# A change to a kernel

A Trainium2 kernel in Tile. Each change is traced through the code before it is run; then its result is given, and at the end why.

## The inputs

From the reference program:

~~~python
D_MODEL = 1024
BATCH = 1
SEQ = 512
DEPTH = 2
GRID_W = 64
CTX_LEN = 256
NORM_EPS = 1e-6
ROPE_THETA = 10000.0
RET_HEADS = 4
RET_DK = 128
RET_DV = 256
RET_CHUNK = 128
SWA_HEADS = 16
SWA_KV_HEADS = 2
SWA_HD = 64
WINDOW = 128
GA_HEADS = 8
GA_KV_HEADS = 2
GA_HD = 128
Q_BLOCK = 128
N_EXPERTS = 16
N_GROUPS = 4
EXPERTS_PER_GROUP = N_EXPERTS // N_GROUPS
TOP_K = 2
D_EXPERT = 512
MOE_BLOCK = 128
RET_QK = RET_HEADS * RET_DK
RET_V = RET_HEADS * RET_DV
SWA_Q = SWA_HEADS * SWA_HD
SWA_KV = SWA_KV_HEADS * SWA_HD
GA_Q = GA_HEADS * GA_HD
GA_KV = GA_KV_HEADS * GA_HD
SPLITS = (RET_QK, RET_QK, RET_V, RET_V, SWA_Q, SWA_KV, SWA_KV, GA_Q, GA_KV, GA_KV, D_MODEL, D_MODEL, D_MODEL)
D_IN = 2 * RET_QK + 2 * RET_V + SWA_Q + 2 * SWA_KV + GA_Q + 2 * GA_KV + 3 * D_MODEL
kernel_name = 'hybrid_retention_swa_gqa_moe_dit'
_drawn_inputs = setup_inputs
def setup_inputs(seed: int = 0) -> dict:
    key = jax.random.key(seed)
    ks = jax.random.split(key, 24)
    f32 = jnp.float32
    nrm = jax.random.normal
    def w(k, shape, fan_in, scale=1.0):
        return nrm(k, shape, f32) * (scale * fan_in ** -0.5)
    def gain(k, shape):
        return 1.0 + 0.02 * nrm(k, shape, f32)
    decay0 = jnp.log(2.0 ** (5.0 + jnp.arange(RET_HEADS, dtype=f32)) - 1.0)
    return {
        'x': nrm(ks[0], (BATCH, SEQ, D_MODEL), f32),
        'c': nrm(ks[1], (BATCH, D_MODEL), f32),
        'ctx': nrm(ks[2], (BATCH, CTX_LEN, D_MODEL), f32),
        'c_ctx': nrm(ks[3], (D_MODEL,), f32),
        'w_mod': w(ks[4], (DEPTH, D_MODEL, 6 * D_MODEL), D_MODEL, 0.5),
        'b_mod': 0.01 * nrm(ks[5], (DEPTH, 6 * D_MODEL), f32),
        'g_norm1': gain(ks[6], (DEPTH, D_MODEL)),
        'g_norm2': gain(ks[7], (DEPTH, D_MODEL)),
        'w_in': w(ks[8], (DEPTH, D_MODEL, D_IN), D_MODEL),
        'ret_decay_logit': decay0 + 0.1 * nrm(ks[9], (DEPTH, 2, RET_HEADS), f32),
        'swa_sink': 0.5 * nrm(ks[10], (DEPTH, SWA_HEADS), f32),
        'g_qnorm': gain(ks[11], (DEPTH, GA_HD)),
        'g_knorm': gain(ks[12], (DEPTH, GA_HD)),
        'w_br_ret': w(ks[13], (DEPTH, RET_V, D_MODEL), RET_V),
        'w_br_swa': w(ks[14], (DEPTH, SWA_Q, D_MODEL), SWA_Q),
        'w_br_ga': w(ks[15], (DEPTH, GA_Q, D_MODEL), GA_Q),
        'w_out': w(ks[16], (DEPTH, D_MODEL, D_MODEL), D_MODEL),
        'w_router': w(ks[17], (D_MODEL, N_EXPERTS), D_MODEL),
        'b_router': 0.01 * nrm(ks[18], (N_EXPERTS,), f32),
        'w_gate': w(ks[19], (DEPTH, N_EXPERTS, D_MODEL, D_EXPERT), D_MODEL),
        'w_up': w(ks[20], (DEPTH, N_EXPERTS, D_MODEL, D_EXPERT), D_MODEL),
        'w_down': w(ks[21], (DEPTH, N_EXPERTS, D_EXPERT, D_MODEL), D_EXPERT),
        'g_final': gain(ks[22], (D_MODEL,)),
    }
def setup_inputs(seed=0):
    import zlib
    import numpy as np
    out = dict(_drawn_inputs(seed))
    spreads = {}
    factors = {'g_norm1': 2.807, 'swa_sink': 64.0, 'g_qnorm': 5.292, 'g_knorm': 8.0, 'g_final': 7.955}
    for name, (base, spread) in spreads.items():
        noise = np.random.default_rng([zlib.crc32(name.encode()), seed]).standard_normal(out[name].shape)
        drawn = base * np.exp(spread * noise) if base else spread * noise
        out[name] = __import__('jax').numpy.asarray(drawn.astype(out[name].dtype))
    for name, factor in factors.items():
        out[name] = (out[name] * factor).astype(out[name].dtype)
    return out
~~~

## The kernel

This version passes the check below. Parts that the changes do not touch are left out, as marked.

~~~python
import math
from contextlib import ExitStack
import concourse.bass as bass
import concourse.tile as tile
from concourse import mybir
from concourse._compat import with_exitstack
F32 = mybir.dt.float32
F32R = mybir.dt.float32r
BF16 = mybir.dt.bfloat16
I32 = mybir.dt.int32
AF = mybir.ActivationFunctionType
OP = mybir.AluOpType
AX = mybir.AxisListType
D = 1024
NIMG, NCTX = 4, 2
NE = 16
EPS = 1e-6
BIG = 1 << 20
RAWB = 4
# ... lines 20 to 26 stand in the diff
    def __init__(self):
        self.raw = self.h = self.l = self.raw_pool = self.part_pool = None
class Weights:
    def __init__(self, nc, specs):
        self.nc, self.specs = nc, specs
        self.loaded = self.made = self.taken = 0
        self.chunks = {}
        self.live = {}
        self.limit = self.stop = len(specs)
        self.owed = None
    def set_pools(self, phase, raw, parts, next_raw, next_parts):
        self.phase = phase
        self.pools = {"raw": raw, "parts": parts, "next_raw": next_raw, "next_parts": next_parts}
        self.load()
    def _room(self, what, i, n):
        kind, phase = self.specs[i][1:]
        for p, tag, cap in self.pools[what if phase == self.phase else "next_" + what]:
            if self.live.get(id(p), 0) + n <= cap:
                self.live[id(p)] = self.live.get(id(p), 0) + n
                return p, tag
        return None
    def load(self):
        while self.loaded < min(self.limit, len(self.specs)):
            i = self.loaded
            ap, kind, phase = self.specs[i]
            if callable(ap):
                ap = ap()
                if ap is None:
                    return
            at = self._room("raw", i, 1)
            if at is None:
                return
            c = self.chunks[i] = Chunk()
            c.raw_pool = at[0]
            c.raw = at[0].tile([128, 1024], F32, tag=at[1], name=f"raw{i}")
            self.nc.sync.dma_start(c.raw, ap)
            self.loaded += 1
    def make(self):
        i = self.made
        if i >= min(self.stop, len(self.specs)):
            return False
        self.load()
        if i >= self.loaded:
            return False
        kind = self.specs[i][1]
        c = self.chunks[i]
        if kind != "raw":
            at = self._room("parts", i, 2)
            if at is None:
                return False
            c.part_pool = at[0]
            c.h = at[0].tile([128, 1024], F32R, tag=at[1], name=f"wh{i}")
            c.l = at[0].tile([128, 1024], F32R, tag=at[1], name=f"wl{i}")
            self.nc.scalar.copy(c.h, c.raw)
            self.low()
            self.owed = c, kind
        self.made += 1
        return True
    def low(self):
        if self.owed:
            c, kind = self.owed
            self.owed = None
            self.nc.vector.tensor_tensor(c.l, c.raw, c.h.bitcast(F32), op=OP.subtract)
            if kind == "split":
                self.free_raw(c)
    def pump(self, n=1, ahead=64):
        for _ in range(n):
# ... lines 94 to 96 left out
    def get(self):
# ... lines 98 to 102 left out
        if self.owed and self.owed[0] is c:
# ... lines 104 to 109 left out
    def free(self, c):
        if c.part_pool is None:
# ... lines 112 to 115 left out
def tile_dit(ctx, tc, a, out):
# ... lines 117 to 119 left out
    const = ctx.enter_context(tc.tile_pool(name="const", bufs=1))
    raw_p = ctx.enter_context(tc.tile_pool(name="raw", bufs=RAWB))
    pool0 = ctx.enter_context(tc.tile_pool(name="pool0", bufs=PG0))
    dram = ctx.enter_context(tc.tile_pool(name="dram", bufs=1, space=bass.MemoryType.DRAM))
    psum = ctx.enter_context(tc.tile_pool(name="psum", bufs=2, space=PSUM))
# ... lines 125 to 130 left out
    def small(shape, dtype, name, bufs=1):
        return const.tile(shape, dtype, tag=name, name=name, bufs=bufs)
# ... lines 133 to 140 left out
    def split(h, l, src):
        nc.scalar.copy(h, src)
        nc.vector.tensor_tensor(l, src, h.bitcast(F32), op=OP.subtract)
    BLK = ["A0", "A1", "S0", "S1", "R0", "R1", "R2", "R3", "U0", "U1", "Gr0", "Gr1", "Gs0", "Gs1", "Ga0", "Ga1"]
    WIN = {b: i for i, b in enumerate(["AK"] + BLK)}
    modd = {l: dram.tile([2, 6, D], F32, name=f"modd{l}") for l in range(2)}
# ... lines 147 to 152 left out
    xa = {l: dram.tile([6, 128, D], F32, name=f"xa{l}") for l in range(2)}
    xb = {0: dram.tile([6, 128, D], F32, name="xb0")}
    h2d = {l: dram.tile([(6 - 2 * l) * 128, D], F32, name=f"h2d{l}") for l in range(2)}
    yd = {l: dram.tile([2 * (6 - 2 * l) * 128, D], F32, name=f"yd{l}") for l in range(2)}
    tabd = {l: dram.tile([768 * NE, 4], I32, name=f"tabd{l}") for l in range(2)}
# ... lines 158 to 164 left out
    def moe_plan(l):
        seq = [("G", 0)]
        for s in range(NE):
            seq.append(("U", s))
            both = [("G", s + 1), ("D", s)] if s + 1 < NE else [("D", s)]
# ... lines 170 to 176 left out
        total, slots = 4 * len(mod_blocks(l)), 3 * nm * 2
# ... lines 178 to 186 left out
    def w_of(l, what, e, c):
        w = a[{"G": "w_gate", "U": "w_up", "D": "w_down"}[what]][l]
        return w[e, c] if isinstance(e, int) else w[bass.ds(e, 1), c].rearrange("o p n -> (o p) n")
    def w_src(l, what, s, c):
        if fixed(l, s) is not None:
# ... lines 192 to 196 left out
    for kind, l, b in plan:
        how, ph = "split", 2 * l
        if kind == "br":
# ... lines 200 to 202 left out
            for m in range(6 if l == 0 else 4):
                specs.append((o_src(l, b, m), how, ph))
                for n in range(2):
                    if m == 0:
                        specs += [(a["w_br"][l, b, n][c], how, ph) for c in range(4)]
                    for _ in range(share.pop(0)):
# ... lines 209 to 225 left out
    def layer_rows(l):
# ... lines 227 to 243 left out
        nc.vector.tensor_tensor(sp[:, 1, :], sink, sinkr[:, :, 0].bitcast(F32), op=OP.subtract)
# ... lines 245 to 281 left out
    wr = small([128, 8, NE], F32, "wr")
    br = small([128, NE], F32, "br")
# ... lines 284 to 293 left out
    nc.vector.tensor_tensor(scT[:, :, 32:34], sc0, scT[:, :, 0:2].bitcast(F32), op=OP.subtract)
# ... lines 295 to 301 left out
    def late_consts():
        for t, n in ((c128, "c128"), (s128, "s128"), (c64, "c64"), (s64, "s64"), (wr, "w_router")):
            nc.sync.dma_start(t, a[n])
        nc.sync.dma_start(br, bc(a["b_router"], NE))
# ... lines 306 to 332 left out
    def mod_gen(l, n, pool, tag):
        v, half = divmod(n, 2)
        def two(name):
            t = pool.tile([2, 1024], F32, tag=tag, name=f"{name}{l}_{n}")
# ... lines 337 to 359 left out
        def fin():
# ... lines 361 to 364 left out
            if g is not None:
# ... lines 366 to 380 left out
    def mod_row(pool, tag, l, j, v, name):
        t = pool.tile([128, D], F32, tag=tag, name=name)
        nc.sync.dma_start(t, bc(modd[l][j, v, :], D))
        return t
    def rstd_of(ss, n, cnt, four=1.0):
        r = small([128, 8], F32, "rstd", bufs=4)
# ... lines 387 to 389 left out
    def row_rstd(x, scratch):
        ss = small([128, 8], F32, "ss", bufs=4)
        nc.scalar.activation(scratch, x, AF.Square, accum_out=ss[:, 0:1])
        return rstd_of(ss[:, 0:1], D, 1)
    def norm_mod(x, h, G, SH, r=None):
        r = row_rstd(x, h) if r is None else r
        nc.vector.scalar_tensor_tensor(h, x, r[:, 0:1], G, op0=OP.mult, op1=OP.mult)
        if SH is not None:
# ... lines 398 to 406 left out
    def dense_block(nm, ms, stat, evac, n=512, cols=None, before=None, when=2):
# ... lines 408 to 419 left out
        for i, u in order:
            m = ms[i]
            if u == 0:
                if before:
                    before(i, m)
                acc[i] = acc_tile(f"ps{nm}_{m}")
# ... lines 426 to 451 left out
    def wide_block(nm, ms, evac, before, more):
        xc = ws.get()
        chunks = []
        for i, m in enumerate(ms):
# ... lines 456 to 459 left out
            for n in range(2):
                ps = acc_tile(f"ps{nm}_{m}{n}")
# ... lines 462 to 481 left out
                yield from more()
# ... lines 483 to 501 left out
    def mixer(l):
        att = ExitStack()
        kv = att.enter_context(tc.tile_pool(name=f"kv{l}", bufs=5))
        pp = att.enter_context(tc.tile_pool(name=f"pp{l}", bufs=6))
        ot = att.enter_context(tc.tile_pool(name=f"ot{l}", bufs=4))
        hp = att.enter_context(tc.tile_pool(name=f"hp{l}", bufs=HP))
# ... lines 508 to 514 left out
        def n1_load(m):
# ... lines 516 to 518 left out
            t = [p.tile([128, D], F32, tag="kv" if p is kv else "ot", name=f"n1{l}{m}{i}") for i, p in enumerate(pick)]
# ... lines 520 to 543 left out
        def n1_put(m):
# ... lines 545 to 547 left out
            ps = [oac_tile(f"h1t{l}_{m}{i}") for i in range(2)]
            for k in range(8):
                nc.tensor.transpose(ps[k // 4][:, k % 4 * 128:k % 4 * 128 + 128], t[:, k * 128:(k + 1) * 128], ident)
            hh = pool0.tile([128, D], F32R, tag="pg", name=f"hH{l}_{m}")
            hl = pool0.tile([128, D], F32R, tag="pg", name=f"hL{l}_{m}")
# ... lines 553 to 564 left out
            for c, f in halves:
                nc.vector.tensor_tensor(hl[:, c], f[:, c], hh[:, c].bitcast(F32), op=OP.subtract)
# ... lines 567 to 574 left out
        if l:
            ws.pump(4)
            gt2 = [[pp.tile([128, 512], F32, tag="P", name=f"gt2{j}{n}") for n in range(2)] for j in range(2)]
# ... lines 578 to 589 left out
        else:
# ... lines 591 to 594 left out
            for n, g in enumerate(gens):
                for i, _ in enumerate(g):
# ... lines 597 to 653 left out
        def head_rstd(src, nh, scr):
            ss = small([128, 8], F32, "ss", bufs=4)
# ... lines 656 to 702 left out
        def dense_gen():
            for kind, ll, b in mixer_plan(l):
# ... lines 705 to 711 left out
                elif b[0] == "R":
# ... lines 713 to 720 left out
        def pause(n):
            for _ in range(n):
                yield
        class Step:
            def __init__(self, kts, need, load, prep, score, vstat, out, pre=None, extra=0):
# ... lines 726 to 728 left out
                self.ns = self.nk + extra
                self.groups = [list(range(i, min(i + 2, len(kts)))) for i in range(0, len(kts), 2)]
                self.P = {}
                self.pend = None
            def S(self, h):
                if h == 0:
                    self.st = small([128, 4, 4], F32, "st", bufs=3)
# ... lines 736 to 738 left out
                nc.vector.reduce_max(st[:, 1, h:h + 1], s[:, 0:self.ns], axis=AX.X, negate=True)
                self.P[h] = pp.tile([128, 768], F32, tag="P", name="P")
                nc.scalar.activation(self.P[h][:, 0:self.ns], s[:, 0:self.ns], AF.Exp, bias=st[:, 1, h:h + 1],
                                     accum_out=st[:, 2, h:h + 1])
            def N(self, h):
                st = self.st
                nc.vector.reciprocal(st[:, 3, h:h + 1], st[:, 2, h:h + 1])
                nc.vector.tensor_scalar(self.P[h][:, 0:self.nk], self.P[h][:, 0:self.nk], st[:, 3, h:h + 1], None,
                                        op0=OP.mult)
            def stage(self, j):
# ... lines 749 to 754 left out
                if j < ng:
                    pt = att_tile("pt")
                    for h in range(4):
                        for gi, i in enumerate(self.groups[j]):
                            nc.tensor.transpose(pt[:, gi * 512 + h * 128:gi * 512 + (h + 1) * 128],
                                                self.P[h][:, i * 128:(i + 1) * 128], ident)
                if self.pend is not None:
# ... lines 762 to 767 left out
                if j < ng:
# ... lines 769 to 773 left out
                    for gi, (i, ph, pl) in enumerate(self.pend):
                        nc.vector.tensor_tensor(pl, pt[:, gi * 512:gi * 512 + 512], ph.bitcast(F32), op=OP.subtract)
# ... lines 776 to 833 left out
        def swa_pre():
# ... lines 835 to 846 left out
            for m in range(0, 6, 2):
# ... lines 848 to 854 left out
                for g in range(2):
# ... lines 856 to 859 left out
                    for o in range(2):
                        nc.vector.scalar_tensor_tensor(kT[g][o * 64:(o + 1) * 64, 1, c], src, 0.125,
                                                       here.bitcast(F32), op0=OP.mult, op1=OP.subtract)
# ... lines 863 to 867 left out
        def swa_step(g, qt, quad):
# ... lines 869 to 877 left out
            def prep():
# ... lines 879 to 885 left out
                for x in range(2):
# ... lines 887 to 889 left out
                    nc.vector.tensor_tensor(qs[ol:oh, :, x, :], pv4[lo:hi], qs[lo:hi, :, x, :].bitcast(F32),
                                            op=OP.subtract)
                qsh[g, qt] = qs
            def score(h, s):
# ... lines 894 to 912 left out
                lastb = {c0 // 512: i for i, (c0, _, _, _) in enumerate(ops)}
# ... lines 914 to 985 left out
        def ret_gen():
            ksc = 128.0 ** -0.5
            tl = {}
            def ld(h, m):
# ... lines 990 to 992 left out
                nc.sync.dma_start(t[:, c0:512], nat[l, f"R{h}"][m, :, c0:512])
                tl[h, m] = t
            def finish(h, qts, o):
# ... lines 996 to 1002 left out
                ss = small([128, 8], F32, "ss", bufs=4)
# ... lines 1004 to 1026 left out
            for h in range(4):
                blk = f"R{h}"
                ds = kv.tile([128, 1408], F32, tag="kv", name=f"rds{l}{h}")
                di = pp.tile([128, 704], F32, tag="P", name="rdi")
                d2 = pp.tile([128, 704], F32, tag="P", name="rd2")
# ... lines 1032 to 1069 left out
                for grp in range(2 if ctx_q else 1):
# ... lines 1071 to 1078 left out
                    for ki, kt in enumerate(kts + [None]):
                        nxt = None
                        if kt is not None:
# ... lines 1082 to 1096 left out
                        if pend is not None:
# ... lines 1098 to 1105 left out
                        if kt is not None:
                            yield 1500
                    if (grp == 1 or not ctx_q) and h < 3:
                        yield from need(*[(f"R{h + 1}", m) for m in range(6)])
# ... lines 1110 to 1131 left out
    def merge(l):
        late = ExitStack()
        ex = late.enter_context(tc.tile_pool(name=f"ex{l}", bufs=EX[l]))
        st = ExitStack()
        bo = st.enter_context(tc.tile_pool(name=f"bo{l}", bufs=PG1))
        rt = st.enter_context(tc.tile_pool(name=f"rt{l}", bufs=1))
# ... lines 1138 to 1140 left out
        ws.set_pools(2 * l, [(raw_p, "raw", RAWB)], [(pool0, "pg", PG0)], [(raw_p, "raw", RAWB), (ex, "ex", EX[l])], [])
        def page(name, dtype=F32):
            return bo.tile([128, D], dtype, tag="pg1", name=name)
        y = {m: page(f"y{l}_{m}") for m in ms}
# ... lines 1145 to 1156 left out
        at = [0]
        yT = {}
        def make_yT(m):
            ps = transpose8(y[m], f"yt{l}_{m}")
            hh = pool0.tile([128, D], F32R, tag="pg", name=f"yH{l}_{m}")
            hl = pool0.tile([128, D], F32R, tag="pg", name=f"yL{l}_{m}")
# ... lines 1163 to 1174 left out
        def more():
            for _ in range(share.pop(0)):
                yield next(mods)
        def branch_gen():
            for b in (2, 1, 0):
# ... lines 1180 to 1193 left out
                def before(i, m, b=b):
                    if b == 2 and i == 1 and l == 0:
                        rows1.append(layer_rows(1))
                    if b == 1 and i == 0:
                        R.prepare()
# ... lines 1199 to 1203 left out
                yield from wide_block(f"b{b}", ms, evac, before=before, more=more)
            assert next(mods, None) is None and not share
        R = Router(tc, nc, rt, small, l, nm, tri, ones, br, oac_tile, tabd[l])
# ... lines 1207 to 1212 left out
        def load_x(m):
            if m < nm:
                xo[m] = page(f"xo{l}_{m}")
                nc.sync.dma_start(xo[m], x_src(m))
        def second(m):
            j = 1 if m >= NIMG else 0
            h = page(f"h2_{l}_{m}")
# ... lines 1220 to 1228 left out
            ps = transpose8(h, f"h2t{l}_{m}")
            hf = page(f"h2T{l}_{m}")
# ... lines 1231 to 1233 left out
            lo = oac_tile(f"lg{l}_{m}")
            for k in range(8):
                mm(lo[:, 0:NE], hf[:, k * 128:(k + 1) * 128], wr[:, k, :], k == 0, k == 7)
            yield from R.tile(m, lo)
# ... lines 1238 to 1245 left out
        def out_phase():
            cap(PG0 - 4)
            def mod_rows(j):
                for t, v in ((gt1, 2), (g2, 4), (sh2, 3)):
                    t.append(mod_row(bo, "pg1", l, j, v, f"m{v}_{l}{j}"))
            mod_rows(0)
            load_x(0)
            load_x(1)
            ws.limit = last_out[l] + FIRST
            ws.load()
            steps = {}
            def step(m):
                if 0 <= m < nm:
                    if m not in steps:
                        steps[m] = second(m)
                    next(steps[m], None)
            chunks = []
            for m in ms:
                if m in (1, nm - 1):
                    assert ws.made == last_out[l], (ws.made, last_out[l])
                    ws.set_pools(2 * l, [(raw_p, "raw", RAWB)], [],
                                 [(raw_p, "raw", RAWB), (ex, "ex", EX[l]),
                                  (pool0, "pg", PG0 - (4 if m == 1 else 2))], [])
                at = {k: (lambda b=b: step(m - b)) for k, b in HOOKS.items()}
                if m == NIMG - 1 and nm > NIMG:
                    at[1, 6] = lambda: mod_rows(1)
                if m + 1 < nm:
                    at[YT] = lambda: make_yT(m + 1)
                XH, XL = yT[m]
                for n in range(2):
                    ps = acc_tile(f"pso_{m}{n}")
                    for k in range(8):
                        if (n, k) in at:
                            at[n, k]()
                        if k == 3:
                            run_conts()
                        if m == 0 and k % 2 == 0:
                            chunks.append(ws.get())
                        c = chunks[4 * n + k // 2]
                        wh = c.h.rearrange("p (k n) -> p k n", k=2)[:, k % 2, :]
                        wl = c.l.rearrange("p (k n) -> p k n", k=2)[:, k % 2, :]
                        mm3(ps, XH[:, k, :], XL[:, k, :], wh, wl, k == 0, k == 7)
                        if k % 2:
                            ws.pump(1)
                            if m == nm - 1:
                                ws.free(c)
                    evac_o(m, n, ps)
            ws.set_pools(2 * l, [(raw_p, "raw", RAWB)], [],
                         [(raw_p, "raw", RAWB), (ex, "ex", EX[l]), (pool0, "pg", PG0)], [])
            last = nm - 1
            for m in (last, last - 1, last, last - 1, last, last - 2, last, last - 1, last, last):
                step(m)
            for m in ms:
                assert next(steps[m], 0) == 0, m
        drive(branch_gen(), [2500])
        out_phase()
        R.finish()
        st.close()
        return R, late, ex
    def moe(l, R, late, ex):
        nm = 6 if l == 0 else 4
        T = nm * 128
        st = ExitStack()
        mw = st.enter_context(tc.tile_pool(name=f"mw{l}", bufs=MW))
        mx = st.enter_context(tc.tile_pool(name=f"mx{l}", bufs=2))
# ... lines 1311 to 1317 stand in the diff
            return t
        def x_parts():
            return mx.tile([128, D], F32R, tag="xH", name="xH"), mx.tile([128, D], F32R, tag="xL", name="xL")
        def X(t):
            ps = transpose8(t, "xbt")
            hh, hl = x_parts()
            split(hh, hl, ps)
            return eight(hh), eight(hl)
        def up_mm(ps, x, h, lo, k0, first, last):
            WH = h.rearrange("p (k n) -> p k n", k=2)
            WL = lo.rearrange("p (k n) -> p k n", k=2)
            for kk in range(2):
                k = k0 + kk
                mm3(ps, x[0][:, k, :], x[1][:, k, :], WH[:, kk, :], WL[:, kk, :], first and kk == 0, last and kk == 1)
        def hidT_tile():
            return mx.tile([128, 2, 4, 128], F32R, tag="hidT", name="hidT", bufs=2 if PAIRS[l] else 1)
        def yo_tile():
            return mx.tile([128, D], F32, tag="yo", name="yo", bufs=YO[l])
        def gs_tile():
            return mx.tile([128, 512], F32, tag="gs", name="gs")
        def hidden_T(hid):
            tp = oac_tile("hidt")
            for k in range(4):
                nc.tensor.transpose(tp[:, k * 128:(k + 1) * 128], hid[:, k * 128:(k + 1) * 128], ident)
            hp2 = hidT_tile()
            split(hp2[:, 0].rearrange("p k t -> p (k t)"), hp2[:, 1].rearrange("p k t -> p (k t)"), tp)
            return hp2
        def down_mm(ps, hT_, h, lo, k):
            for n in range(2):
                c = slice(n * 512, (n + 1) * 512)
                mm3(ps[:, c], hT_[:, 0, k, :], hT_[:, 1, k, :], h[:, c], lo[:, c], k == 0, k == 3)
        if PAIRS[l]:
            srec = mx.tile([128, NS, 4], I32, tag="srec", name="srec", bufs=1)
            prec = mx.tile([128, 4, 4], I32, tag="prec", name="prec", bufs=1)
        gt2row = None
        if l == 1:
            gt2row = mx.tile([128, D], F32, tag="gt2", name="gt2row", bufs=1)
            nc.sync.dma_start(gt2row, bc(modd[1][0, 5, :], D))
        def finish_block(ps, r):
            yo = yo_tile()
            w = r[:, 2:3].bitcast(F32)
            if l == 0:
                nc.scalar.activation(yo, ps, AF.Copy, scale=w)
            else:
                nc.vector.scalar_tensor_tensor(yo, ps, w, gt2row, op0=OP.mult, op1=OP.mult)
            nc.gpsimd.indirect_dma_start(
                out=yd[l], out_offset=bass.IndirectOffsetOnAxis(ap=r[:, 1:2], axis=0),
                in_=yo, in_offset=None, bounds_check=2 * T - 1, oob_is_err=False)
        def used(ch):
            ws.pump(2, LEAD)
            ws.free(ch)
        def silu(gp, gs=None):
            gs = gs_tile() if gs is None else gs
            nc.scalar.activation(gs, gp, AF.Silu)
            return gs
        def late_block(j):
            r = mx.tile([128, 4], I32, tag="rec2", name="rec2", bufs=1)
            at = mx.tile([128, 1], I32, tag="at2", name="at2", bufs=1)
            nc.vector.tensor_copy(at, R.at[:, bass.ds(j, 1)])
            R.record(r, at)
            e = nc.values_load(R.more_e[0:1, bass.ds(j, 1)], engines=[mybir.EngineType.SP], min_val=0, max_val=NE - 1)
            w = [[mw.tile([128, 1024], dt, tag="mw", name=f"w2{i}{n}") for n, dt in enumerate((F32, F32R, F32R))]
                 for i in range(LB)]
            def part(what, i):
                raw, h, lo = w[i % LB]
                nc.sync.dma_start(raw, w_of(l, what, e, i % 4))
                split(h, lo, raw)
                return h, lo
            x2 = X(gather(r))
            g, u = acc_tile("g2"), acc_tile("u2")
            for i in range(8):
                up_mm(g if i < 4 else u, x2, *part("GU"[i // 4], i), 2 * (i % 4), i % 4 == 0, i % 4 == 3)
            gs2 = silu(g)
            nc.vector.tensor_tensor(gs2, gs2, u, op=OP.mult)
            h2 = hidden_T(gs2)
            yp2 = att_tile("yp2")
# ... lines 1394 to 1401 stand in the diff
            r = place(l, s)
            return [srec[:, r, :]] + ([prec[:, r, :]] if s in PAIRS[l] else [])
        recs = [rec_of(s) for s in range(NE)]
        queue = [r for rr in recs for r in rr]
        xg = []
# ... lines 1407 to 1413 stand in the diff
            for s in range(AHEAD, NE):
                slot_e[l, s] = nc.values_load(R.order[0:1, place(l, s):place(l, s) + 1],
                                              engines=[mybir.EngineType.SP], min_val=0, max_val=NE - 1)
            ws.load()
        ws.pump(LEAD, LEAD)
        xs = {0: [X(xg.pop(0))]}
        next_gather()
        if PAIRS[l]:
            for r in range(len(PAIRS[l])):
                R.record(prec[:, r, :], R.pat[:, r:r + 1])
        def gate(s, c0, c1, ps):
            for c in range(c0, c1):
                ch = ws.get()
                for i, x in enumerate(xs[s]):
                    up_mm(ps[i], x, ch.h, ch.l, 2 * c, c == 0, c == 3)
                used(ch)
        def products(s, name):
            return [acc_tile(name)] + ([oac_tile(name + "2")] if len(recs[s]) == 2 else [])
        gp = products(0, "g")
        gate(0, 0, 4, gp)
        gs = [silu(g) for g in gp]
        if PAIRS[l]:
            R.sort_records(srec, gs_tile())
        for s in range(NE):
            nx = s + 1 < NE
            pair = len(recs[s]) == 2
            if nx and not pair:
                xs[s + 1] = [X(xg.pop(0))]
                next_gather()
            up = products(s, "u")
# ... lines 1444 to 1458 stand in the diff
                hT_ = [hidden_T(h) for h in gs]
                if nx:
                    gate(s + 1, HIDAT, 4, gp)
                    gs = [silu(g) for g in gp]
            yp = [att_tile("yps") for _ in recs[s]]
            for k in range(4):
                ch = ws.get()
                for y, h in zip(yp, hT_):
                    down_mm(y, h, ch.h, ch.l, k)
                used(ch)
            ws.low()
            for y, r in zip(yp, recs[s]):
                finish_block(y, r)
            if pair and nx:
                gp = products(s + 1, "g")
                gate(s + 1, 0, 4, gp)
                gs = [silu(g) for g in gp]
            xs.pop(s)
        st.close()
        late.close()
    for l in range(2):
        ws.set_pools(2 * l, *mixer_pools)
        mixer(l)
        moe(l, *merge(l))
    def page(name):
        return pool0.tile([128, D], F32, tag="pg", name=name)
    gf = page("gf")
    nc.sync.dma_start(gf, bc(a["g_final"], D))
    xt, y0, y1, rs = {}, {}, {}, {}
    for m in range(NIMG):
        xt[m] = page(f"cx{m}")
        nc.sync.dma_start(xt[m], xa[1][m])
    for m in range(NIMG):
        y0[m], y1[m] = page(f"cy{m}"), page(f"cz{m}")
        nc.sync.dma_start(y0[m], yd[1][m * 128:(m + 1) * 128, :])
        nc.sync.dma_start(y1[m], yd[1][512 + m * 128:512 + (m + 1) * 128, :])
    def last(m):
        nc.vector.scalar_tensor_tensor(xt[m], xt[m], rs[m][:, 0:1], gf, op0=OP.mult, op1=OP.mult)
        nc.sync.dma_start(out[0, m * 128:(m + 1) * 128, :], xt[m])
    for m in range(NIMG):
        nc.vector.tensor_tensor(xt[m], xt[m], y0[m], op=OP.add)
        nc.vector.tensor_tensor(xt[m], xt[m], y1[m], op=OP.add)
        rs[m] = row_rstd(xt[m], y0[m])
        if m:
            last(m - 1)
    last(NIMG - 1)
QUANTUM = {0: 2000, 1: 2150}
QRET = {0: 2000, 1: 2150}
# ... lines 1507 to 1513 stand in the diff
ST0 = 0
HIDAT = 2
YT = (0, 2)
HOOKS = {(0, 0): 1, (0, 1): 2, (0, 4): 1, (0, 5): 3, (1, 0): 2, (1, 3): 1}
LEAD = 3
FIRST = 22
NEXT = 28
def fixed(l, s):
    if not PAIRS[l]:
        return s
    return NS + s if s < AHEAD else None
def place(l, s):
    if s in PAIRS[l]:
        return PAIRS[l].index(s)
    rest = [i for i in range(AHEAD, NE) if i not in PAIRS[l]]
    return len(PAIRS[l]) + rest.index(s)
class Router:
    def __init__(self, tc, nc, rt, small, l, nt, tri, ones, br, oac_tile, tabd):
        self.tc, self.nc, self.rt, self.l, self.nt = tc, nc, rt, l, nt
        self.tri, self.ones, self.br = tri, ones, br
        self.oac_tile, self.tabd = oac_tile, tabd
        self.rec = small([128, NE, 4], I32, "rec")
        self.order = small([128, NS], I32, "order")
        self.orderf = small([128, NS], F32, "orderf")
        self.pat = small([128, 4], I32, "pat")
        self.eidx = small([128, NE], F32, "eidx")
        self.more_e = small([128, SLOTS], I32, "more_e")
        self.nmore = small([128, 1], I32, "nmore")
        self.at = small([128, SLOTS], I32, "more_at")
        self.spacer = small([1, 1], F32, "spacer")
        self.scat = []
    def prepare(self):
        nc, nt, rt, l = self.nc, self.nt, self.rt, self.l
        T = nt * 128
        self.recs = rt.tile([128, 6, 2, 4], I32, name=f"recs{l}")
        nc.vector.memset(self.recs, 0)
        nc.gpsimd.iota(self.recs[:, 0:nt, :, 0], pattern=[[128, nt], [0, 2]], base=0, channel_multiplier=1)
        nc.gpsimd.iota(self.recs[:, 0:nt, :, 1], pattern=[[128, nt], [T, 2]], base=0, channel_multiplier=1)
        nc.gpsimd.iota(self.eidx, pattern=[[1, NE]], base=0, channel_multiplier=0,
                       allow_small_or_imprecise_dtypes=True)
        self.before = rt.tile([128, 4, 4], F32, name=f"before{l}")
        nc.gpsimd.iota(self.before, pattern=[[1, 4], [-1, 4]], base=0, channel_multiplier=0,
                       allow_small_or_imprecise_dtypes=True)
        nc.vector.tensor_scalar(self.before, self.before, 0.0, None, op0=OP.is_gt)
        self.bw = rt.tile([128, 10, NE], F32, name=f"bw{l}")
        self.sl = rt.tile([128, 2, SLOTS, NE], F32, name=f"sl{l}")
        if PAIRS[l]:
            self.so = rt.tile([128, NS, NS], F32, name=f"so{l}")
        self.slot = rt.tile([128, SLOTS], F32, name=f"slot{l}")
        self.rows = rt.tile([128, SLOTS], F32, name=f"rows{l}")
        nc.gpsimd.iota(self.slot, pattern=[[1, SLOTS]], base=0, channel_multiplier=0,
                       allow_small_or_imprecise_dtypes=True)
        nc.gpsimd.iota(self.rows, pattern=[[128 * NE, SLOTS]], base=128 * NE, channel_multiplier=NE,
                       allow_small_or_imprecise_dtypes=True)
        ini = rt.tile([128, 96, 4], I32, name=f"ini{l}")
        nc.vector.memset(ini, 0)
        nc.vector.memset(ini[:, :, 1], BIG)
        nc.sync.dma_start(self.tabd.rearrange("(p r) f -> p r f", p=128), ini)
        self.cum = rt.tile([128, 7, NE], BF16, name=f"cum{l}")
        self.cumf = rt.tile([128, 7, NE], F32, name=f"cumf{l}")
# ... lines 1574 to 1576 left out
    def ranks(self, out, b, ng, n, tmp):
# ... lines 1578 to 1586 left out
        nc.vector.reduce_sum(out, t0, axis=AX.X)
    def tile(self, m, lo):
        nc, rt, l = self.nc, self.rt, self.l
        tt = nc.vector.tensor_tensor
        stt = nc.vector.scalar_tensor_tensor
        w = rt.tile([128, 16, NE], F32, tag="rw", name=f"rw{l}_{m}", bufs=2)
        s = w[:, 0, :]
        nc.scalar.activation(s, lo[:, 0:NE], AF.Sigmoid)
# ... lines 1595 to 1603 left out
        stt(top, rk, 2.0, b4, op0=OP.is_lt, op1=OP.mult)
        gs = w[:, 12, 0:4]
        nc.vector.reduce_sum(gs, top, axis=AX.X)
        gr = w[:, 12, 4:8]
        self.ranks(gr[:, None, :], gs[:, None, :], 1, 4, (t0[:, 0:1], t1[:, 0:1]))
# ... lines 1609 to 1612 left out
        for j in range(2):
            stt(M[:, j, :].rearrange("p (g e) -> p g e", e=4), rk, float(j), sel16, op0=OP.is_equal, op1=OP.mult)
        bb = rt.tile([128, NE], BF16, tag="bb", name=f"bb{l}_{m}", bufs=2)
        tt(bb, M[:, 0, :], M[:, 1, :], op=OP.add)
        tt(self.cumf[:, m + 1, :], self.cumf[:, m, :], bb, op=OP.add)
        nc.vector.tensor_copy(self.cum[:, m + 1, :], self.cumf[:, m + 1, :])
        two = [128, 2, NE]
        tt(w[:, 2:4, :], M, s[:, None, :].to_broadcast(two), op=OP.mult)
        ww = w[:, 15, 0:4]
        nc.vector.reduce_sum(ww[:, 0:2], w[:, 2:4, :], axis=AX.X)
        tt(ww[:, 2:3], ww[:, 0:1], ww[:, 1:2], op=OP.add)
        nc.vector.reciprocal(ww[:, 3:4], ww[:, 2:3])
        wd = self.recs[:, m, :, 2:3].bitcast(F32)
        nc.vector.tensor_scalar(wd[:, :, 0], ww[:, 0:2], ww[:, 3:4], None, op0=OP.mult)
        yield
        ps = self.oac_tile(f"rk{l}_{m}")
        nc.tensor.matmul(ps[:, 0:NE], self.tri, bb, start=True, stop=False)
        nc.tensor.matmul(ps[:, 0:NE], self.ones, self.cum[:, m, :], start=False, stop=True)
        row = w[:, 4, :]
        stt(row, ps[:, 0:NE], float(NE), self.eidx, op0=OP.mult, op1=OP.add)
        tt(w[:, 6:8, :], M, row[:, None, :].to_broadcast(two), op=OP.mult)
        nc.vector.reduce_sum(w[:, 15, 4:6], w[:, 6:8, :], axis=AX.X)
        nc.vector.tensor_copy(self.idx[:, m, :], w[:, 15, 4:6])
        for j in range(2):
            nc.gpsimd.memset(self.spacer, 0.0)
            st = nc.gpsimd.indirect_dma_start(
                out=self.tabd, out_offset=bass.IndirectOffsetOnAxis(ap=self.idx[:, m, j:j + 1], axis=0),
                in_=self.recs[:, m, j, :], in_offset=None)
            for o in self.scat:
                self.tc.declare_no_dep(st.ins, o.ins, reason="each record has a row of its own")
            self.scat.append(st)
        yield
    def finish(self):
        nc, nt = self.nc, self.nt
        ps = self.oac_tile(f"cnt{self.l}")
        nc.tensor.matmul(ps[:, 0:NE], self.ones, self.cum[:, nt, :], start=True, stop=True)
        nc.scalar.dma_start(self.rec.rearrange("p e f -> p (e f)"),
                            self.tabd.rearrange("(s e) f -> s (e f)", e=NE)[0:128, :])
        self.blocks(ps[:, 0:NE])
    def record(self, out, at):
        self.nc.gpsimd.indirect_dma_start(
            out=out, out_offset=None, in_=self.tabd,
            in_offset=bass.IndirectOffsetOnAxis(ap=at, axis=0))
    def running(self, a, b, n):
        nc = self.nc
        d = 1
        while d < n:
            nc.vector.tensor_tensor(b[:, d:n], a[:, d:n], a[:, 0:n - d], op=OP.add)
            nc.vector.tensor_copy(b[:, 0:d], a[:, 0:d])
            a, b = b, a
            d *= 2
        return a
    def blocks(self, count):
        nc = self.nc
        tt, ts, stt = nc.vector.tensor_tensor, nc.vector.tensor_scalar, nc.vector.scalar_tensor_tensor
        w, sl, slot, rows = self.bw, self.sl, self.slot, self.rows
        P = len(PAIRS[self.l])
        extra, taken = w[:, 0], w[:, 1]
# ... lines 1671 to 1679 stand in the diff
            tt(rank, self.eidx[:, 0:NS], c, op=OP.subtract)
            ts(rank, rank, c[:, NS - 1:NS], None, op0=OP.add)
            stt(t, c, -1.0, rank, op0=OP.add, op1=OP.subtract)
            tt(t, t, more, op=OP.mult)
            tt(rank, rank, t, op=OP.add)
            nc.vector.memset(taken, 0.0)
            stt(taken[:, 0:NS], rank, float(P), more, op0=OP.is_lt, op1=OP.mult)
            tt(extra, extra, taken, op=OP.subtract)
            shape = [128, NS, NS]
            m = self.so
            places = self.eidx[:, 0:NS, None].to_broadcast(shape)
            experts = self.eidx[:, None, 0:NS].to_broadcast(shape)
            tt(m, rank[:, None, :].to_broadcast(shape), places, op=OP.is_equal)
            tt(m, m, experts, op=OP.mult)
            nc.vector.reduce_sum(self.orderf, m, axis=AX.X)
            nc.vector.tensor_copy(self.order, self.orderf)
            ts(self.pat[:, 0:P], self.orderf[:, 0:P], rows[:, 0:1], None, op0=OP.add)
        a = self.running(w[:, 0], w[:, 7], NE)
        shape = [128, SLOTS, NE]
        m, c = sl[:, 0], sl[:, 1]
        total = a[:, None, :].to_broadcast(shape)
        tt(m, total, slot[:, :, None].to_broadcast(shape), op=OP.is_le)
        tt(c, total, m, op=OP.mult)
        e, k = w[:, 8, 0:SLOTS], w[:, 9, 0:SLOTS]
        nc.vector.reduce_sum(e, m, axis=AX.X)
        nc.vector.reduce_max(k, c, axis=AX.X)
        ts(e, e, float(NE - 1), None, op0=OP.min)
        stt(k, k, -128.0 * NE, rows, op0=OP.mult, op1=OP.add)
        tt(k, k, e, op=OP.add)
        if P:
            tt(m, self.eidx[:, None, :].to_broadcast(shape), e[:, :, None].to_broadcast(shape), op=OP.is_equal)
            tt(m, m, taken[:, None, :].to_broadcast(shape), op=OP.mult)
            b = w[:, 5, 0:SLOTS]
            nc.vector.reduce_sum(b, m, axis=AX.X)
# ... lines 1714 to 1720 stand in the diff
        n = NS * NS
        shape = [128, NS, NS]
        one = scratch[:, 0:n].rearrange("p (r e) -> p r e", r=NS)
        t = scratch[:, n:2 * n].rearrange("p (r e) -> p r e", r=NS)
        f = scratch[:, 2 * n:2 * n + NS]
        tt(one, self.orderf[:, :, None].to_broadcast(shape), self.eidx[:, None, 0:NS].to_broadcast(shape),
           op=OP.is_equal)
        for i in range(3):
            src = self.rec[:, 0:NS, i]
            if i == 2:
                src = self.rec[:, :, 2:3].bitcast(F32)[:, 0:NS, 0]
            tt(t, one, src[:, None, :].to_broadcast(shape), op=OP.mult)
            if i == 2:
                nc.vector.reduce_sum(srec[:, :, 2:3].bitcast(F32)[:, :, 0], t, axis=AX.X)
            else:
                nc.vector.reduce_sum(f, t, axis=AX.X)
                nc.vector.tensor_copy(srec[:, :, i], f)
def _layout(np, inputs):
    f = lambda n: np.asarray(inputs[n])
    def chunked(w):
        w = w.reshape(w.shape[:-1] + (w.shape[-1] // 1024, 1024))
        return np.moveaxis(w, -2, -3)
    r = {}
    r["x"] = f("x")[0]
    r["ctx"] = f("ctx")[0]
    r["cc"] = np.stack([f("c")[0], f("c_ctx")], 0).reshape(2, 8, 128).transpose(2, 1, 0)
    r["w_mod"] = f("w_mod").reshape(2, 8, 128, 12, 512).transpose(0, 3, 2, 1, 4).reshape(2, 12, 128, 4096)
    r["w_mod"] = chunked(r["w_mod"])
    r["b_mod"] = f("b_mod")
    r["g_norm1"], r["g_norm2"] = f("g_norm1"), f("g_norm2")
    start, widths = {}, [("q_r", 512), ("k_r", 512), ("v_r", 1024), ("u_r", 1024), ("q_s", 1024), ("k_s", 128),
                         ("v_s", 128), ("q_a", 1024), ("k_a", 256), ("v_a", 256), ("a_r", 1024), ("a_s", 1024),
                         ("a_a", 1024)]
    at = 0
    for n, w in widths:
        start[n] = at
        at += w
    win = f("w_in")
    col = lambda n, c0, c1: list(range(start[n] + c0, start[n] + c1))
    blocks = [col("k_a", 0, 128) + col("v_a", 0, 128) + col("k_a", 128, 256) + col("v_a", 128, 256)]
    for n in ("q_a", "q_s"):
        blocks += [col(n, 0, 512), col(n, 512, 1024)]
    for h in range(4):
        blocks.append(col("q_r", h * 128, h * 128 + 128) + col("k_r", h * 128, h * 128 + 128)
                      + col("v_r", h * 256, h * 256 + 256))
    for n in ("u_r", "a_r", "a_s", "a_a"):
        blocks += [col(n, 0, 512), col(n, 512, 1024)]
    r["w_in"] = np.stack([win[:, :, b].reshape(2, 8, 128, 512).transpose(0, 2, 1, 3).reshape(2, 128, 4096)
                          for b in blocks], 1)
    sk = col("k_s", 0, 128) + col("v_s", 0, 128)
    r["w_sk"] = win[:, :, sk].reshape(2, 8, 128, 256).transpose(0, 2, 1, 3).reshape(2, 128, 2048)
    ret, swa, ga = f("w_br_ret"), f("w_br_swa"), f("w_br_ga")
    rows = []
    for g in range(2):
        for quad in range(2):
            for j in range(2):
# ... lines 1777 to 1828 left out
~~~

## The check

Each version is built for the chip and then run in the instruction-level simulator with its race detector on. The run must end, and the outputs must be finite and agree with the reference within bounds. A version can fail by a data race, a semaphore race, a deadlock, NaN or inf, wrong values, a read of memory that it has not written, or a refusal by the build. The simulator fills memory that was never written with NaN and refuses most reads of bytes that still belong to an earlier tile. Tile gives a tile its slot at its first write; tiles of one tag take their slots in the order in which the code first writes them, while other ready work may be reordered; a deadlock over slots is found when the kernel is built.

## Change 1, to the kernel above

~~~diff
--- before.py
+++ after.py
@@ -20,7 +20,7 @@
 PG0 = 22
 PG1 = 14
 MW = 8
-EX = {0: 5, 1: 5}
+EX = {0: 3, 1: 5}
 LB = 2
 RING = 10
 class Chunk:
@@ -1311,7 +1311,7 @@
         ws.set_pools(2 * l + 1, [(raw_p, "raw", RAWB), (pool0, "pg", PG0), (ex, "ex", EX[l])], [(mw, "mw", MW)],
                      [(raw_p, "raw", RAWB)], [(pool0, "pg", RING)])
         def gather(r):
-            t = mx.tile([128, D], F32, tag="xg", name="xg", bufs=1)
+            t = mx.tile([128, D], F32, tag="xg", name="xg", bufs=XG[l])
             nc.gpsimd.indirect_dma_start(
                 out=t, out_offset=None, in_=h2d[l],
                 in_offset=bass.IndirectOffsetOnAxis(ap=r[:, 0:1], axis=0))
@@ -1394,8 +1394,6 @@
             for k in range(4):
                 down_mm(yp2, h2, *part("D", 8 + k), k)
             finish_block(yp2, r)
-        with tc.For_i(0, nc.values_load(R.nmore[0:1, 0:1], min_val=0, max_val=SLOTS)) as j:
-            late_block(j)
         def rec_of(s):
             if fixed(l, s) is not None:
                 return [R.rec[:, fixed(l, s), :]]
@@ -1407,7 +1405,10 @@
         def next_gather():
             if queue:
                 xg.append(gather(queue.pop(0)))
-        next_gather()
+        for _ in range(XG[l]):
+            next_gather()
+        with tc.For_i(0, nc.values_load(R.nmore[0:1, 0:1], min_val=0, max_val=SLOTS)) as j:
+            late_block(j)
         ws.limit = len(ws.specs)
         ws.load()
         if PAIRS[l]:
@@ -1444,15 +1445,15 @@
             gate(s, 0, 4, up)
             for h, u in zip(gs, up):
                 nc.vector.tensor_tensor(h, h, u, op=OP.mult)
+            if pair:
+                hT_ = [hidden_T(h) for h in gs]
             if nx and pair:
                 xs[s + 1] = [X(xg.pop(0))]
                 next_gather()
             elif nx and len(recs[s + 1]) == 2:
                 xs[s + 1].append(X(xg.pop(0)))
                 next_gather()
-            if pair:
-                hT_ = [hidden_T(h) for h in gs]
-            else:
+            if not pair:
                 if nx:
                     gp = products(s + 1, "g")
                     gate(s + 1, 0, HIDAT, gp)
@@ -1507,7 +1508,8 @@
 HP = 13
 PAIRS = {0: (6, 9, 12), 1: ()}
 AHEAD = 3
-YO = {0: 1, 1: 1}
+YO = {0: 2, 1: 1}
+XG = {0: 2, 1: 1}
 NS = NE - AHEAD
 SLOTS = 12
 SKEW = 0
@@ -1671,9 +1673,16 @@
         ts(extra, count, 128.0, None, op0=OP.is_gt)
         for b in range(2, self.nt):
             stt(extra, count, float(128 * b), extra, op0=OP.is_gt, op1=OP.add)
+        n = w[:, 5, 0:2]
+        nc.vector.reduce_sum(n[:, 0:1], extra, axis=AX.X)
         if P:
             more, t = w[:, 2, 0:NS], w[:, 5, 0:NS]
             ts(more, extra[:, 0:NS], 1.0, None, op0=OP.min)
+            nc.vector.reduce_sum(n[:, 1:2], more, axis=AX.X)
+            stt(n[:, 0:1], n[:, 1:2], float(P), n[:, 0:1], op0=OP.min, op1=OP.subtract)
+            ts(n[:, 0:1], n[:, 0:1], -1.0, None, op0=OP.mult)
+        nc.vector.tensor_copy(self.nmore, n[:, 0:1])
+        if P:
             nc.vector.tensor_copy(w[:, 3, 0:NS], more)
             c = self.running(w[:, 3], w[:, 4], NS)[:, 0:NS]
             rank = w[:, 6, 0:NS]
@@ -1714,7 +1723,6 @@
             stt(k, b, 128.0 * NE, k, op0=OP.mult, op1=OP.add)
         nc.vector.tensor_copy(self.at, k)
         nc.vector.tensor_copy(self.more_e, e)
-        nc.vector.tensor_copy(self.nmore, a[:, NE - 1:NE])
     def sort_records(self, srec, scratch):
         nc = self.nc
         tt = nc.vector.tensor_tensor
~~~

### Trace

1. The hunks in order.
- `EX[0]` goes from 5 to 3: pool `ex0`, and the caps given to `ws.set_pools`.
- `gather`: tag `xg` takes `bufs=XG[l]`, 2 in layer 0 and 1 in layer 1.
- The `For_i` over `late_block(j)` leaves its place before `rec_of`.
- It returns after a new loop of `XG[l]` calls of `next_gather()`.
- In the expert loop, `hidden_T` of a pair moves ahead of `X(...)` for the next expert (tags `hidT`, `xH`, `xL`).
- `YO[0]` goes from 1 to 2; `XG` is new.
- `blocks`: `nmore` is computed early in `w[:, 5, 0:2]` and the copy at the end goes.

2. `EX[0]`: does a count depend on 5? The caps are `EX[l]` at every printed use, and `_room` refuses when `live + n` passes the cap, after which `load` returns without taking a tile. Three slots mean fewer raw chunks in flight in that pool. The printed assertion `ws.made == last_out[l]` concerns made chunks, whose parts go to `pool0` in that phase, not to `ex`. Chunks of the expert phase can still go to `raw_p`, then `ex`, then `pool0`. Lines 94 to 109 of `pump` and `get` are left out, so how `get` reacts to a chunk not yet loaded is not seen. Nothing printed breaks.

3. Space during `moe(0)`. A `[128, 1024]` F32 tile is 4 KiB per partition. `ex0` gives back 2 × 4 = 8 KiB; `xg` takes 4 more and `yo` 4 more. The balance is 0 while `ex0` lives, and `late.close()` comes after `st.close()`, so the pools coexist. In `merge(0)` the sum falls by 8 KiB. Space closes.

4. `XG` as a name: it is a module global beside `YO`, read at call time inside `gather` and `moe`. It is defined for both keys, so the name resolves.

5. The gathers before the loop, layer 0. `recs[0]`, `recs[1]` and `recs[2]` are `R.rec[:, NS + s, :]`, since `fixed` is not None for `s < AHEAD`. So the first two queue entries read `R.rec`, which `finish` loads by `nc.scalar.dma_start(self.rec...)`. They do not need `srec` or `prec`, which are written later. The data read is therefore valid. In layer 1, `PAIRS` is empty, `fixed` returns `s`, and the one gather reads `R.rec[:, 0, :]`. Valid too.

6. Slots of `xg` through the moved loop, layer 0. Trip 0 of `for _ in range(XG[l]): next_gather()` appends tile T0 to `xg`, first written by `nc.gpsimd.indirect_dma_start(out=t, ...)`: slot 0. Trip 1 appends T1: slot 1. The tag has two slots and both are now taken. The next code is `with tc.For_i(...) as j: late_block(j)`. Inside, `x2 = X(gather(r))` calls the same `gather`, so it asks for a third `xg` tile T2, first written in the loop body. When does a slot come free? T0's reader is `xs = {0: [X(xg.pop(0))]}`, which stands after the loop, after `ws.pump(LEAD, LEAD)`. T1's reader is `xs[s + 1] = [X(xg.pop(0))]` at `s = 0`, later still.

7. Can T0's reader come ahead of the loop? It cannot: the transposes inside `X` are traced after the block, and they write tiles of `att`, a tag that the body's own `X` writes first in code order. The count is a register value, `nc.values_load(R.nmore[0:1, 0:1], ...)`, so the body must be built even if it would run zero times; the slot has to be assigned when the kernel is built. Tiles of one tag are first written in code order, so T2 takes its slot from T0 after T0's release. That release depends on all T0's accessors, the `X` after the loop among them. The loop body waits for `X`, and `X` stands behind the loop. That is a cycle.

8. Did the earlier arrangement have the same cycle? With the loop ahead of the first `next_gather()` the sole slot was empty when the body asked for it, and `X` inside the same body read the tile before its end. So the order of these two pieces of code decides it. Layer 1 repeats the fault: `XG[1] = 1`, one gather fills the only slot, and the body asks for it again.

9. Other tiles that `late_block` needs: `mw` takes 6 of 8, and no `mw` part is made before `ws.pump(LEAD, LEAD)`, which follows the loop. `yo`, `gs`, `hidT`, `xH` and `xL` have no earlier holder either. Only `xg` is held over the loop.

10. The pair reorder. At `s = 6`, `hT_` takes two `hidT` slots (`bufs=2`), then `X` takes an `xH`/`xL` slot that `xs[6]` has finished with after `gate(s, 0, 4, up)`. `gs` is written by the multiply before `hidden_T` reads it. The non-pair branch keeps its products and gate under `if not pair`. This ordering closes.

11. `nmore` arithmetic. `n[:, 0:1]` is the sum of `extra`, `[128, 16]` to `[128, 1]`. With `P = 3`, `n[:, 1:2]` counts experts among the first 13 with more rows. The `stt` gives min(count, 3) − total, and the factor −1.0 gives total − min(count, 3). Later `taken` marks `rank < P` among `more`, so `extra − taken` sums to the same number when ranks are distinct. With example values of 5 blocks over 4 such experts the result is 5 − 3 = 2. With `P = 0` it is the plain sum, which equals the old `a[:, NE - 1:NE]`.

12. Overlap in the scratch: `t = w[:, 5, 0:NS]` covers `n`. The first printed write of `t` is `stt(t, c, -1.0, rank, ...)`, after `tensor_copy(self.nmore, n[:, 0:1])`. The Trainium skill warns that the VectorE pipeline drain does not make a same-engine read-after-write safe without a semaphore; these are ordinary tile accesses, and Tile tracks them and emits the waits. All operands are SBUF float32 and the copy converts small integers to I32, which is legal. Closed.

13. Weighing. The arithmetic, the space and the pair reorder hold on the printed lines. The held `xg` slots do not: in both layers every slot is taken by a gather whose reader is after the loop, and the body's own `gather(r)` needs one of them. This does not depend on the data or the schedule. The forecast is a deadlock over the slots of `xg`, found at the build, in layer 0 first.

Verdict before the run: it deadlocks (chance of passing: 4 in 100).

### Result

The version deadlocked.

~~~text
DeadlockException: Deadlock detected!
Tile xg_12640 (needed by I-12606, BassTileLoopBlock from kernel.py::1410) is waiting for a slot of tag 'xg' (without tag= or offset=, a tile's tag is its name) of pool 'mx0' (bufs=2); all of that tag's slots are held by xg_12584, xg_12588.
If the tiles on a line above must be live at the same time, raise bufs= for their tag or give some of them another tag.
  line 1834, in kernel: nc, feeds = build(_layout(_np, inputs))
  line 1828, in build: with _tile.TileContext(nc) as tc:
~~~

## Trying a fix

Steps 6 and 7 found it: xg_12584 and xg_12588 are the early gathers that fill the 2 slots of `xg` in `mx0`; xg_12640 is the loop's own gather. The loop needs another slot without further space, for both layers; step 9's idle `mw` slots supply it.

~~~diff
--- before.py
+++ after.py
@@ -1311,6 +1311,7 @@
         ws.set_pools(2 * l + 1, [(raw_p, "raw", RAWB), (pool0, "pg", PG0), (ex, "ex", EX[l])], [(mw, "mw", MW)],
                      [(raw_p, "raw", RAWB)], [(pool0, "pg", RING)])
-        def gather(r):
-            t = mx.tile([128, D], F32, tag="xg", name="xg", bufs=XG[l])
+        def gather(r, t=None):
+            if t is None:
+                t = mx.tile([128, D], F32, tag="xg", name="xg", bufs=XG[l])
             nc.gpsimd.indirect_dma_start(
                 out=t, out_offset=None, in_=h2d[l],
@@ -1384,5 +1385,5 @@
                 split(h, lo, raw)
                 return h, lo
-            x2 = X(gather(r))
+            x2 = X(gather(r, mw.tile([128, D], F32, tag="mw", name="xg2")))
             g, u = acc_tile("g2"), acc_tile("u2")
             for i in range(8):
~~~

The body takes 7 of 8 `mw` slots, one for the gathered rows and six for weights, and asks for no `xg`. No part is made in `mw` before the loop, so nothing there waits on later code, in either layer. Tile size and pool totals stay equal. The remaining risk is a fault hidden behind the build, such as one from the three `ex` slots with `pump` and `get` left out, or from the reordered pair; both seem small. Chance of passing: 85 in 100.

The patched version passed the check.

The patch cures the fault for the check. The run confirms that the build can give the loop body its tile for gathered rows from `mw` in both layers, with the early gathers kept. How often the check's inputs make the body run is not printed, and the patched version was not run on a chip. It gives up one of the two spare `mw` slots inside the loop, which the weights there did not use. No other printed place asks for `xg` across the loop. The hunks were run together, so none is proven alone.

## Why change 1 failed

The rule is the check's: tiles of one tag are first written in code order, and a deadlock over slots is found when the kernel is built. The dynamic loop is scheduled as one block. The readers of the held tiles are the transposes in the `X` calls after it; they write tiles of `att`, a tag that the body's own `X` writes first in code order, so they cannot come ahead of the block that waits for them. Before the change the loop stood ahead of the first `next_gather()`, so no gathered tile was held on entry.

On a chip. The build stops while the instructions are being ordered, so no program exists and nothing reaches a chip.

The trace in hindsight. The forecast was right. Steps 6 and 7 decided it.

A false statement stands in step 9: "Only `xg` is held over the loop." In layer 1 `gt2row` is also written before the loop, read by `finish_block` inside it and read again after it; it has tag `gt2` of its own, and no later tile asks for that slot, so it blocks nothing.

Step 8's layer 1 claim follows from `XG[1] = 1` but was not run, since the build stopped in `mx0`. The pass of the patched version settles for the check the space in step 3 and the pair reorder in step 10, and it agrees with the `nmore` arithmetic in step 11 on the check's inputs. Step 2 rested partly on left-out lines of `pump` and `get`, and said so.

To carry over. When a prefetch is moved ahead of a dynamic loop, count the slots of its tag still held on entry, and check whether the loop body asks for the same tag while the readers of the held tiles stand after the loop.
